# A change to a kernel

A Trainium2 kernel in Tile. Each change is traced through the code before it is run; then its result is given, and at the end why.

## The inputs

From the reference program:

~~~python
D_MODEL = 1024
BATCH = 1
SEQ = 256
DEPTH = 2
CHUNK = 64
EPS = 1e-6
CONV_CH = D_MODEL // 2
CONV_WIDTH = 31
GLA_HEADS = 4
GLA_DK = D_MODEL // 16
GLA_DV = D_MODEL // 8
GLA_GATE_RANK = 16
GLA_GATE_TAU = 16.0
FOX_HEADS = 16
FOX_HD = D_MODEL // FOX_HEADS
Q_BLOCK = 128
PEER_HEADS = 8
PEER_NKEYS = 128
PEER_N = PEER_NKEYS * PEER_NKEYS
PEER_QDIM = 256
PEER_TOPK = 16
PEER_TOKEN_BLOCK = 128
EVEN_IN = 2 * CONV_CH + 2 * GLA_HEADS * GLA_DK + 2 * GLA_HEADS * GLA_DV + GLA_GATE_RANK
ODD_IN = 3 * FOX_HEADS * FOX_HD + FOX_HEADS
DEPTH_2 = 1
N_Q_HEADS = 8
N_KV_HEADS = 2
HEAD_DIM = 64
Q_GROUP = N_Q_HEADS // N_KV_HEADS
ATT_WIDTH = N_Q_HEADS * HEAD_DIM
KV_WIDTH = N_KV_HEADS * HEAD_DIM
WINDOW = 128
ATT_BLOCK = 128
SGU_WIDTH = D_MODEL // 2
SGU_GROUPS = 8
SGU_GROUP_DIM = SGU_WIDTH // SGU_GROUPS
SGU_CHUNK = 128
N_BRANCHES = 2
IN_WIDTH = ATT_WIDTH + 2 * KV_WIDTH + 2 * SGU_WIDTH + N_BRANCHES * D_MODEL
D_FF = 256 * ((8 * D_MODEL // 3 + 255) // 256)
def setup_inputs(seed=0):
    out = dict(first_inputs(seed))
    for name, value in second_inputs(seed + 1).items():
        if name != "x":
            out[name + "_2"] = value
    return out
def setup_inputs(seed=0):
    import zlib
    import numpy as np
    out = dict(_drawn_inputs(seed))
    spreads = {}
    factors = {'ev_conv_ln_b': 4.533,
     'ev_gate_b': 2.918,
     'od_q_norm_g': 4.445,
     'od_k_norm_g': 4.658,
     'ffn_norm': 3.79,
     'q_norm_2': 8.0,
     'k_norm_2': 8.0,
     'sinks_2': 115.264,
     'sgu_norm_2': 5.371,
     'conv_b_2': 4.786,
     'b_s_2': 3.157,
     'ffn_norm_2': 2.836}
    for name, (base, spread) in spreads.items():
        noise = np.random.default_rng([zlib.crc32(name.encode()), seed]).standard_normal(out[name].shape)
        drawn = base * np.exp(spread * noise) if base else spread * noise
        out[name] = jnp.asarray(drawn.astype(out[name].dtype))
    for name, factor in factors.items():
        out[name] = (out[name] * factor).astype(out[name].dtype)
    return out
~~~

## The kernel

This version passes the check below. Parts that the changes do not touch are left out, as marked.

~~~python
from collections import deque
from contextlib import ExitStack
import numpy as np
import concourse.bass as bass
import concourse.tile as tile
from concourse import mybir
from concourse._compat import with_exitstack
F32 = mybir.dt.float32
F32R = mybir.dt.float32r
BF16 = mybir.dt.bfloat16
I32 = mybir.dt.int32
U32 = mybir.dt.uint32
AF = mybir.ActivationFunctionType
OP = mybir.AluOpType
AX = mybir.AxisListType
PSUM = bass.MemoryType.PSUM
P = 128
S = 256
D = 1024
KD = 8
EPS = 1e-6
NEG = -1e30
NFF = 22
NUP = 44
CONVW = 31
NCAND = 50
NCH = 128
LEVELS = (32, 16, 8, 4, 2, 1)
ACT_HOT = 3
G_COST = 1500
E_SLACK = 2000
CONV_PE = 8
U_SLACK = 1500
def _cols(v):
    return np.asarray(v).reshape(-1, P).T
def _blk_t(w):
    c = w.shape[1] // P
    return w.reshape(KD, P, c, P).transpose(2, 1, 0, 3).reshape(c, P, KD * P)
def _layout_cols():
    names = [("ev_norm", 8), ("od_norm", 8), ("ffn0", 8), ("ffn1", 8), ("mix2", 8), ("ffn2", 8),
             ("convw", 4 * CONVW), ("convb", 4), ("lng", 4), ("lnb", 4), ("glag", 1),
             ("odq", 1), ("odk", 1), ("q2", 1), ("k2", 1), ("sinks", 8),
             ("cw2", 3 * NUP), ("cb2", NUP), ("fgb", 16)]
    off, at = {}, 0
    for n, w in names:
        off[n] = (at, w)
        at += w
    return off, at
COLS, NCOLS = _layout_cols()
def _head_perm():
    order = []
    for i in range(4):
        for h in (i, i + 4):
            order.extend(range(h * 64, (h + 1) * 64))
    return np.array(order)
def _constants():
    i = np.arange(P)
    ident = np.eye(P, dtype=np.float32)
    ones = np.ones((P, P), np.float32)
# ... lines 60 to 71 left out
    qi = i[:, None]
    kj = np.arange(2 * P)[None, :]
    dist = qi + P - kj
    valid = (dist >= 0) & (dist < P)
    slopes = np.exp2(-8.0 * (np.arange(8, dtype=np.float32) + 1.0) / 8)
    alibi = np.where(valid[:, None, :], -slopes[None, :, None] * dist[:, None, :].astype(np.float32), NEG)
    sel = np.zeros((P, 16, P), np.float32)
    for h in range(16):
        sel[h, h, :] = 1.0
    return {
        "c_base": np.concatenate([ident, ones, bd64, upper, tri64, iota, causal], 1).astype(np.float32),
        "c_lmask": lmask,
        "c_alibi": alibi.astype(np.float32).reshape(P, 8 * 2 * P),
        "c_sel": sel[:16].reshape(16, 16 * P),
    }
def _pairs():
    out = []
    for a in range(16):
        for b in range(16):
            if (a + 1) * (b + 1) <= 16:
                out.append((a, b))
    return out
assert len(_pairs()) == NCAND
def host_layout(v):
# ... lines 96 to 98 left out
    def rep(a, n):
        return np.broadcast_to(np.asarray(a).reshape(1, -1), (P, n))
    two = lambda a: np.concatenate([a, a]).reshape(P, 1)
    parts = {
# ... lines 103 to 105 left out
        "convw": v["ev_conv_w"][0].reshape(CONVW, 4, P).transpose(2, 1, 0).reshape(P, 4 * CONVW),
        "convb": _cols(v["ev_conv_b"][0]), "lng": _cols(v["ev_conv_ln_g"][0]),
        "lnb": _cols(v["ev_conv_ln_b"][0]), "glag": _cols(v["ev_gla_norm_g"][0]),
        "odq": two(v["od_q_norm_g"][0]), "odk": two(v["od_k_norm_g"][0]),
        "q2": two(v["q_norm_2"][0]), "k2": two(v["k_norm_2"][0]),
# ... lines 111 to 150 left out
STREAM = [("s_even", 28), ("s_wq0", 16), ("s_u0", NCH), ("s_v0", NCH), ("s_odd", 32), ("s_wq1", 16),
          ("s_u1", NCH), ("s_v1", NCH), ("s_mix2", 46), ("s_up", NUP), ("s_down", NFF)]
class Background:
    def __init__(self):
        self.q = deque()
        self.credit = 0.0
    def add(self, gen):
        self.q.append(gen)
    def _one(self):
        try:
            return next(self.q[0])
        except StopIteration:
            self.q.popleft()
            return 0.0
    def run(self, ns):
        if not self.q:
            self.credit = 0.0
            return
        self.credit += ns
        while self.q and self.credit > 0:
            self.credit -= self._one()
    def drain(self):
        while self.q:
            self._one()
        self.credit = 0.0
class Flow:
    def __init__(self):
        self.active = []
    def add(self, gen):
        self.active.append(gen)
    def step(self):
        self.active = [g for g in self.active if next(g, self) is not self]
    def drain(self):
        while self.active:
            self.step()
class Stream:
    def __init__(self, nc, pool, aps, raw, parts, look):
        self.nc, self.pool, self.aps = nc, pool, aps
        self.raw_n, self.parts_n, self.look = raw, parts, look
        self.raws, self.split = deque(), deque()
        self.i_dma = self.i_split = self.i_use = 0
        self.n = len(aps)
    def _dma(self):
        t = self.pool.tile([P, D], F32, tag="w_raw", name="w_raw", bufs=self.raw_n)
        self.nc.sync.dma_start(t, self.aps[self.i_dma])
        self.raws.append(t)
        self.i_dma += 1
    def _split(self):
        nc = self.nc
        while self.i_dma < min(self.n, self.i_split + self.raw_n):
            self._dma()
        raw = self.raws.popleft()
        hi = self.pool.tile([P, D], F32R, tag="w_hi", name="w_hi", bufs=self.parts_n)
        lo = self.pool.tile([P, D], F32R, tag="w_lo", name="w_lo", bufs=self.parts_n)
        nc.scalar.activation(hi, raw, AF.Copy)
        nc.vector.tensor_sub(lo, raw, hi.bitcast(F32))
        self.split.append((hi, lo))
        self.i_split += 1
    def prime(self):
        while self.i_split < min(self.n, self.i_use + self.look):
            self._split()
    def get(self):
        self.i_use += 1
        while self.i_split < min(self.n, self.i_use + self.look):
            self._split()
        return self.split.popleft()
@with_exitstack
def body(ctx: ExitStack, tc: tile.TileContext, a, out, phases=(0, 6)):
    nc = tc.nc
    ctx.enter_context(tc.manual_schedule())
    base = ctx.enter_context(tc.tile_pool(name="base", bufs=1))
    ring = ctx.enter_context(tc.tile_pool(name="ring", bufs=1))
    psum = ctx.enter_context(tc.tile_pool(name="psum", bufs=1, space=PSUM))
    def pj(name="pj"):
        return psum.tile([P, 512], F32, tag="pj", name=name, bufs=2)
    def pa(name="pa"):
        return psum.tile([P, 512], F32, tag="pa", name=name, bufs=2)
    def acc(i, name="acc"):
        return psum.tile([P, 512], F32, tag=f"acc{i}", name=f"{name}{i}")
    xT = base.tile([P, KD, S], F32, name="xT")
    cols = base.tile([P, NCOLS], F32, name="cols")
    cb = base.tile([P, 7 * P], F32, name="cb")
    epst = base.tile([P, 1], F32, name="epst")
    for k in range(0, KD, 2):
        nc.sync.dma_start(xT[:, k:k + 2], a["xT"][:, k:k + 2])
    nc.scalar.dma_start(cb, a["c_base"])
    nc.scalar.dma_start(cols, a["colp"])
    scr = base.tile([P, 1], F32, name="scr")
    nc.vector.memset(epst, EPS)
    ident, ones, bd64, upper, tri64, iota, causal = [cb[:, i * P:(i + 1) * P] for i in range(7)]
    def col(name, i=0, n=1):
        at, w = COLS[name]
        assert i + n <= w
        return cols[:, at + i:at + i + n]
    aps = []
    for name, n in STREAM:
        for i in range(n):
            aps.append(a[name][i])
    st = Stream(nc, ring, aps, raw=3, parts=3, look=2)
    bg = Background()
    flow = Flow()
    def mm(o, l, r, start, stop):
        nc.tensor.matmul(o, l, r, start=start, stop=stop, skip_group_check=True)
    def mm3(o, l, r, start, stop):
        mm(o, l[0], r[0], start, False)
        mm(o, l[0], r[1], False, False)
        mm(o, l[1], r[0], False, stop)
    def split_to(hi, lo, src):
        nc.scalar.activation(hi, src, AF.Copy)
        nc.vector.tensor_sub(lo, src, hi.bitcast(F32))
    def new_h(pool):
        return (pool.tile([P, KD, S], F32R, name="h_hi", tag="h_hi"),
                pool.tile([P, KD, S], F32R, name="h_lo", tag="h_lo"))
    def preload(func):
        nc.scalar.activation(scr, epst, func)
    def bcast_rows(o, src):
        nc.tensor.transpose(o, src.to_broadcast([P, P]), ident)
    def norm_h(pool, gain, room=None):
        h = new_h(pool)
        if room is None:
            room = pool.tile([P, KD, S], F32, name="n_room")
        ps = pa("n_ps")
        for k in range(KD):
            nc.scalar.activation(room[:, k], xT[:, k], AF.Square)
            for tb in range(2):
                mm(ps[:, tb:tb + 1], room[:, k, tb * P:(tb + 1) * P], ones[:, 0:1], k + tb == 0, k == KD - 1)
        rs = base.tile([P, 2], F32, name="n_rs", tag="n_rs")
        nc.scalar.activation(rs, ps[:, 0:2], AF.Sqrt, bias=epst, scale=1.0 / D)
        nc.vector.reciprocal(rs, rs)
        rb = pa("n_rb")
        for tb in range(2):
            bcast_rows(rb[:, tb * P:(tb + 1) * P], rs[:, tb:tb + 1])
        if st.i_use == 0:
            st.prime()
        for k in range(KD + 1):
            if k < KD:
                nc.vector.scalar_tensor_tensor(room[:, k], xT[:, k], col(gain, k), rb[:, :S],
                                               op0=OP.mult, op1=OP.mult)
                nc.scalar.activation(h[0][:, k], room[:, k], AF.Copy)
            if k > 0:
                nc.vector.tensor_sub(h[1][:, k - 1], room[:, k - 1], h[0][:, k - 1].bitcast(F32))
        return h
    def proj_t(h, o, ks=tuple(range(KD)), w=None, w_off=0):
        if w is None:
            w = st.get()
        for k in ks:
            wk = [t[:, w_off + k * P:w_off + (k + 1) * P] for t in w]
            mm3(o, wk, [t[:, k] for t in h], k == ks[0], k == ks[-1])
    def out_proj(y, ks=tuple(range(KD))):
        for n in range(KD):
            ps = pj("wo")
            proj_t(y, ps[:, :S], ks)
            residual(n, ps[:, :S])
            if n == KD - 3:
                preload(AF.Sqrt)
    def proj_small(h, w, o, m):
        for k in range(KD):
            wk = [t[:, k * m:(k + 1) * m] for t in w]
            mm3(o, wk, [t[:, k] for t in h], k == 0, k == KD - 1)
    def residual(n, ps):
        nc.vector.tensor_add(xT[:, n], xT[:, n], ps)
    def even():
        with ExitStack() as es:
            sp = es.enter_context(tc.tile_pool(name="ev", bufs=1))
            tp = es.enter_context(tc.tile_pool(name="ev_t", bufs=2))
            gw = sp.tile([P, KD * 16], F32, name="glrw")
            gw2 = sp.tile([17, S], F32, name="gw2")
            lmask = sp.tile([P, 7, P], F32, name="lmask")
            nc.gpsimd.dma_start(gw, a["glrw"])
            nc.gpsimd.dma_start(gw2, a["gw2"])
            nc.gpsimd.dma_start(lmask, a["c_lmask"].rearrange("p (l t) -> p l t", l=7))
            h = norm_h(sp, "ev_norm")
            f2 = lambda t: t.rearrange("p a b -> p (a b)")
            y = (sp.tile([P, KD, S], F32R, name="y_hi"), sp.tile([P, KD, S], F32R, name="y_lo"))
            ub = sp.tile([P, 4, 30 + S], F32, name="ub")
            yc = sp.tile([P, 4, S], F32, name="yc")
            yp = sp.tile([P, 4, S], F32, name="yp")
            nc.vector.memset(ub[:, :, 0:30], 0.0)
            kT = sp.tile([P, 2, S], F32, name="kT")
            qT = sp.tile([P, 2, S], F32, name="qT")
            bT = sp.tile([P, 2, S], F32, name="bT")
            vn = sp.tile([P, 2, 512], F32, name="vn")
            sr = sp.tile([P, 4, S], F32, name="sr")
            eb = sp.tile([P, 2, S], F32, name="eb")
            qe = sp.tile([P, 2, S], F32, name="qe")
            kd = sp.tile([P, 2, S], F32, name="kd")
            kdn = sp.tile([P, 2, S], F32, name="kdn")
            stt = sp.tile([P, 2, 3, P], F32, name="state")
            zs = [sp.tile([P, 2, S], F32, name=f"z{half}") for half in LEVELS]
            def decays():
                gws = (sp.tile([P, KD * 16], F32R, name="gws_h"), sp.tile([P, KD * 16], F32R, name="gws_l"))
                split_to(gws[0], gws[1], gw)
                yield
                glr = sp.tile([17, S], F32, name="glr")
                nc.vector.memset(glr, 1.0)
                ps = pa("glr_ps")
                proj_small(h, gws, ps[:16, :S], 16)
                yield
                nc.scalar.activation(glr[:16], ps[:16, :S], AF.Copy)
                yield
                la = sp.tile([P, 2, S], F32, name="la")
                ps = pa("z_ps")
                for tb in range(2):
                    mm(ps[:, tb * S:(tb + 1) * S], glr[:, tb * P:(tb + 1) * P], gw2, tb == 0, tb == 1)
                yield
                zab = tp.tile([P, 512], F32, name="zab", tag="t512")
                nc.scalar.activation(zab, ps, AF.Abs)
                nc.scalar.activation(zab, zab, AF.Exp, scale=-1.0)
                nc.scalar.activation(zab, zab, AF.Ln, bias=1.0)
                nc.vector.scalar_tensor_tensor(f2(la), ps, 0.0, zab, op0=OP.min, op1=OP.subtract)
                yield
                ps = pa("b_ps")
                for p in range(2):
                    for tb in range(2):
                        mm(ps[:, p * S + tb * P:p * S + (tb + 1) * P], la[:, tb, p * P:(p + 1) * P], tri64,
                           p + tb == 0, p + tb == 2)
                yield
                nc.vector.tensor_copy(f2(bT), ps)
                yield
            def conv(c):
                nc.vector.tensor_scalar(yc[:, c], ub[:, c, CONV_PE:CONV_PE + S], col("convw", c * CONVW + CONV_PE),
                                        col("convb", c), op0=OP.mult, op1=OP.add)
                yield 300
                for j in range(CONV_PE + 1, CONVW):
                    nc.vector.scalar_tensor_tensor(yc[:, c], ub[:, c, j:j + S], col("convw", c * CONVW + j),
                                                   yc[:, c], op0=OP.mult, op1=OP.add)
                    yield 400
            def conv_pe(c, pe):
                for j in range(CONV_PE):
                    dg = tp.tile([P, P], F32, name="dg", tag="dg", bufs=4)
                    nc.scalar.activation(dg, ident, AF.Copy, scale=col("convw", c * CONVW + j))
                    mm(pe, dg, ub[:, c, j:j + S], j == 0 and c % 2 == 0, j == CONV_PE - 1)
                    if j % 2:
                        yield
                nc.scalar.activation(yp[:, c], pe, AF.Copy)
            flow.add(decays())
            pe = [acc(2, "pe"), acc(3, "pe")]
            for c in range(4):
                pv = pj("aval")
                proj_t(h, pv[:, :S])
                flow.step()
                bg.run(E_SLACK)
                pg = pj("agate")
                proj_t(h, pg[:, :S])
                sg = tp.tile([P, S], F32, name="sg", tag="t256")
                nc.scalar.activation(sg, pg[:, :S], AF.Sigmoid)
                nc.vector.tensor_mul(ub[:, c, 30:], pv[:, :S], sg)
                bg.add(conv(c))
                flow.add(conv_pe(c, pe[c // 2][:, (c % 2) * S:(c % 2 + 1) * S]))
                flow.step()
                bg.run(E_SLACK)
            for t, scale in ((kT, 1.0), (qT, 0.125)):
                for p in range(2):
                    ps = pj("kq")
                    proj_t(h, ps[:, :S])
                    nc.scalar.activation(t[:, p], ps[:, :S], AF.Copy, scale=scale)
                    flow.step()
                    bg.run(E_SLACK)
            flow.drain()
            def levels():
                nc.scalar.activation(f2(eb), f2(bT), AF.Exp)
                b4 = f2(bT).rearrange("p (c t) -> p c t", t=64)
                nc.vector.tensor_sub(f2(kd).rearrange("p (c t) -> p c t", t=64),
                                     b4[:, :, 63:64].to_broadcast([P, 8, 64]), b4)
                nc.scalar.activation(f2(kd), f2(kd), AF.Exp)
                nc.vector.tensor_mul(f2(qe), f2(qT), f2(eb))
                nc.vector.tensor_mul(f2(kd), f2(kd), f2(kT))
                yield
                ps = pa("kd_ps")
                for tb in range(2):
                    for p in range(2):
                        nc.tensor.transpose(ps[:, tb * S + p * P:tb * S + (p + 1) * P],
                                            kd[:, p, tb * P:(tb + 1) * P], ident)
                nc.scalar.activation(f2(kdn), ps, AF.Copy)
                v4 = lambda t, half: f2(t).rearrange("p (b s t) -> p b s t", s=2, t=half)
                for half, z in zip(LEVELS, zs):
                    nb = 512 // (2 * half)
                    bb = f2(bT).rearrange("p (b t) -> p b t", t=2 * half)
                    nc.vector.tensor_sub(f2(z).rearrange("p (b t) -> p b t", t=2 * half), bb,
                                         bb[:, :, half - 1:half].to_broadcast([P, nb, 2 * half]))
                    zz = v4(z, half)
                    nc.scalar.activation(zz[:, :, 0], zz[:, :, 0], AF.Exp, scale=-1.0)
                    nc.scalar.activation(zz[:, :, 1], zz[:, :, 1], AF.Exp)
                    if half in (16, 4):
                        yield
                yield
                for half, z in zip(LEVELS, zs):
                    zz = v4(z, half)
                    nc.vector.tensor_mul(zz[:, :, 0], zz[:, :, 0], v4(kT, half)[:, :, 0])
                    nc.vector.tensor_mul(zz[:, :, 1], zz[:, :, 1], v4(qT, half)[:, :, 1])
                    if half in (16, 4):
                        yield
            flow.add(levels())
            va = [acc(0, "va"), acc(1, "va")]
            for j in range(4):
                w = st.get()
                for kk in range(2):
                    k = 2 * j + kk
                    for tb in range(2):
                        hk = [t[:, k, tb * P:(tb + 1) * P] for t in h]
                        mm3(va[tb], hk, [t[:, kk * 512:(kk + 1) * 512] for t in w], k == 0, k == KD - 1)
                flow.step()
                bg.run(E_SLACK)
            for tb in range(2):
                nc.scalar.activation(vn[:, tb], va[tb], AF.Copy)
            flow.drain()
            def states():
                for c in range(3):
                    tb, r = divmod(c, 2)
                    ps = pa("s_ps")
                    for p in range(2):
                        for e in range(2):
                            hd = 2 * p + e
                            mm(ps[e * 64:(e + 1) * 64, p * P:(p + 1) * P],
                               kdn[r * 64:(r + 1) * 64, tb, hd * 64:(hd + 1) * 64],
                               vn[r * 64:(r + 1) * 64, tb, hd * P:(hd + 1) * P], p == 0, True)
                    for p in range(2):
                        if c == 0:
                            nc.vector.tensor_copy(stt[:, p, 0], ps[:, p * P:(p + 1) * P])
                        else:
                            nc.vector.scalar_tensor_tensor(stt[:, p, c], stt[:, p, c - 1],
                                                           eb[:, p, c * 64 + 63:c * 64 + 64],
                                                           ps[:, p * P:(p + 1) * P], op0=OP.mult, op1=OP.add)
                    yield
            zl = [(z, z) for z in zs] + [(kT, qT)]
            oT = [acc(0, "oT"), acc(1, "oT")]
            started = set()
            def inner(hd, tb):
                p, e = divmod(hd, 2)
                pr = slice(e * 64, (e + 1) * 64)
                ts = slice(tb * P, (tb + 1) * P)
                pm = [pj("pm"), pa("pm")] if tb else [acc(2, "pm"), acc(3, "pm")]
                for l, (za, zb) in enumerate(zl):
                    mm(pm[l // 4][:, (l % 4) * P:(l % 4 + 1) * P], za[pr, p, ts], zb[pr, p, ts],
                       l % 4 == 0, True)
                yield
                sm = tp.tile([P, 7, P], F32, name="sm", tag="sm", bufs=3)
                nc.vector.tensor_mul(f2(sm[:, :4]), pm[0], f2(lmask[:, :4]))
                nc.vector.tensor_mul(f2(sm[:, 4:]), pm[1][:, :3 * P], f2(lmask[:, 4:]))
                yield
                for l in range(7):
                    mm(oT[p][:, e * S + tb * P:e * S + (tb + 1) * P], vn[:, tb, hd * P:(hd + 1) * P], sm[:, l],
                       p not in started, l == 6)
                    started.add(p)
                for c in (2 * tb, 2 * tb + 1):
                    if c > 0:
                        mm(oT[p][:, e * S + c * 64:e * S + (c + 1) * 64], stt[pr, p, c - 1],
                           qe[pr, p, c * 64:(c + 1) * 64], False, True)
                yield
            flow.add(states())
            for hd in range(4):
                ps = pj("r")
                proj_t(h, ps[:, :S])
                nc.scalar.activation(sr[:, hd], ps[:, :S], AF.Silu)
                flow.step()
                bg.run(2000)
                for tb in range(2):
                    flow.add(inner(hd, tb))
                    flow.step()
                    bg.run(2000)
            preload(AF.Sqrt)
            flow.drain()
            ps = pa("o_ps")
            for p in range(2):
                sq = tp.tile([P, 512], F32, name="osq", tag="t512")
                nc.scalar.activation(sq, oT[p], AF.Square)
                for i in range(4):
                    mm(ps[:, 4 * p + i:4 * p + i + 1], sq[:, i * P:(i + 1) * P], ones[:, 0:1], p + i == 0, True)
            rs = tp.tile([P, 8], F32, name="ors", tag="ors")
            nc.scalar.activation(rs, ps[:, 0:8], AF.Sqrt, bias=epst, scale=1.0 / P)
            nc.vector.reciprocal(rs, rs)
            bg.run(3000)
            for p in range(2):
                rb = acc(2 + p, "rb")
                for i in range(4):
                    bcast_rows(rb[:, i * P:(i + 1) * P], rs[:, 4 * p + i:4 * p + i + 1])
                g = f2(sr[:, 2 * p:2 * p + 2])
                nc.vector.tensor_mul(g, g, rb)
                t = tp.tile([P, 512], F32, name="oy", tag="t512")
                nc.vector.scalar_tensor_tensor(t, oT[p], col("glag"), g, op0=OP.mult, op1=OP.mult)
                split_to(f2(y[0][:, 4 + 2 * p:6 + 2 * p]), f2(y[1][:, 4 + 2 * p:6 + 2 * p]), t)
            bg.drain()
            nc.vector.tensor_add(f2(yc), f2(yc), f2(yp))
            st2 = tp.tile([P, 4], F32, name="cst", tag="cst")
            ps = pa("mu_ps")
            for c in range(4):
                for tb in range(2):
                    mm(ps[:, tb:tb + 1], yc[:, c, tb * P:(tb + 1) * P], ones[:, 0:1], c + tb == 0, c == 3)
            nc.vector.tensor_scalar(st2[:, 0:2], ps[:, 0:2], 1.0 / 512, None, op0=OP.mult)
            mb = pa("mu_b")
            for tb in range(2):
                bcast_rows(mb[:, tb * P:(tb + 1) * P], st2[:, tb:tb + 1])
            sq = sp.tile([P, 4, S], F32, name="csq")
            ps = pa("var_ps")
            for c in range(4):
                nc.vector.tensor_sub(yc[:, c], yc[:, c], mb[:, :S])
                nc.scalar.activation(sq[:, c], yc[:, c], AF.Square)
                for tb in range(2):
                    mm(ps[:, tb:tb + 1], sq[:, c, tb * P:(tb + 1) * P], ones[:, 0:1], c + tb == 0, c == 3)
            nc.scalar.activation(st2[:, 2:4], ps[:, 0:2], AF.Sqrt, bias=epst, scale=1.0 / 512)
            preload(AF.Silu)
            nc.vector.reciprocal(st2[:, 2:4], st2[:, 2:4])
            rb = pa("rs_b")
            for tb in range(2):
                bcast_rows(rb[:, tb * P:(tb + 1) * P], st2[:, 2 + tb:3 + tb])
            for c in range(4):
                nc.vector.tensor_mul(yc[:, c], yc[:, c], rb[:, :S])
                nc.scalar.activation(sq[:, c], yc[:, c], AF.Silu, scale=col("lng", c), bias=col("lnb", c))
                split_to(y[0][:, c], y[1][:, c], sq[:, c])
            out_proj(y, (4, 5, 6, 7, 0, 1, 2, 3))
    def peer(l):
        with ExitStack() as es:
            sp = es.enter_context(tc.tile_pool(name=f"pe{l}", bufs=1))
            tp = es.enter_context(tc.tile_pool(name=f"pe_t{l}", bufs=2))
            X = sp.tile([P, NCH, S], F32, name="X")
            NT = 12
            tail = X.rearrange("p c t -> p (c t)")
            cur = [NCH * S]
            def carve(n):
                cur[0] -= n
                return tail[:, cur[0]:cur[0] + n]
            qT = carve(16 * S).rearrange("p (b t) -> p b t", b=16)
            keys = carve(16 * P)
            sc = carve(32 * P).rearrange("p (b t n) -> p b t n", b=16, t=2)
            sc2 = [carve(P) for _ in range(2)]
            v16 = carve(512).rearrange("p (t e h r) -> p t e h r", t=2, e=2, h=8)
            i16 = carve(512).rearrange("p (t e h r) -> p t e h r", t=2, e=2, h=8)
            iu = carve(512).bitcast(U32).rearrange("p (t e h r) -> p t e h r", t=2, e=2, h=8)
            cand = carve(16 * NCAND).rearrange("p (g n) -> p g n", n=NCAND)
            pay = carve(16 * NCAND).rearrange("p (g n) -> p g n", n=NCAND)
            cand2 = [carve(NCAND) for _ in range(2)]
# ... lines 582 to 593 left out
            routed = sp.tile([P, 4, S], F32, name="routed")
            e1T, ne1T, e2T, gT = [routed[:, i] for i in range(4)]
            def topk(b, tb):
                e, hd = b % 2, b // 2
                s, s2 = sc[:, b, tb], sc2[tb]
                vv, ii = v16[:, tb, e, hd], iu[:, tb, e, hd]
                nc.vector.max(vv[:, 0:8], s)
                nc.vector.match_replace(s2, vv[:, 0:8], s, -3.0e38)
                nc.vector.max(vv[:, 8:16], s2)
                yield 600
                nc.vector.max_index(ii[:, 0:8], vv[:, 0:8], s)
                nc.vector.max_index(ii[:, 8:16], vv[:, 8:16], s2)
                yield 400
            def route():
                nc.vector.tensor_copy(i16.rearrange("p t e h r -> p (t e h r)"),
                                      iu.rearrange("p t e h r -> p (t e h r)"))
                nc.vector.tensor_scalar(i16[:, :, 0].rearrange("p t h r -> p t (h r)"),
                                        i16[:, :, 0].rearrange("p t h r -> p t (h r)"), 128.0, None, op0=OP.mult)
                yield 600
                for src, dst in ((v16, cand), (i16, pay)):
                    for tb in range(2):
# ... lines 615 to 627 left out
                        assert at + 8 == NCAND
                        yield 1200
                for g in range(16):
                    c2 = cand2[g % 2]
# ... lines 632 to 635 left out
                    nc.vector.max_index(pu[:, g, 8:16], gv[:, g, 8:16], c2)
                    yield 650
                nc.vector.tensor_copy(pf, pu)
                for g in range(16):
                    eq = eqt[g % 2]
                    nc.vector.tensor_tensor(eq, iota[:, 0:NCAND].unsqueeze(1).to_broadcast([P, 16, NCAND]),
                                            pf[:, g].unsqueeze(2).to_broadcast([P, 16, NCAND]), op=OP.is_equal)
                    nc.vector.tensor_tensor(eq, eq, pay[:, g].unsqueeze(1).to_broadcast([P, 16, NCAND]), op=OP.mult)
                    nc.vector.tensor_reduce(ef[:, g], eq, axis=AX.X, op=OP.add)
                    yield 2700
                nc.vector.tensor_copy(gsum, gv[:, :, 0])
                nc.vector.tensor_sub(gv, gv, gsum.unsqueeze(2).to_broadcast([P, 16, 16]))
                nc.scalar.activation(gv, gv, AF.Exp)
                nc.vector.tensor_reduce(gsum, gv, axis=AX.X, op=OP.add)
                nc.vector.reciprocal(gsum, gsum)
                nc.vector.tensor_mul(gv, gv, gsum.unsqueeze(2).to_broadcast([P, 16, 16]))
                yield 1200
                ef2 = ef.rearrange("p g r -> p (g r)")
                nc.vector.tensor_copy(ei, ef2)
                nc.vector.tensor_single_scalar(ei, ei, 7, op=OP.arith_shift_right)
                nc.vector.tensor_copy(e1, ei)
                nc.vector.scalar_tensor_tensor(e2, e1, -128.0, ef2, op0=OP.mult, op1=OP.add)
                yield 900
                gv2 = gv.rearrange("p g r -> p (g r)")
                for src, dst in ((e1, e1T), (e2, e2T), (gv2, gT)):
                    ps = pa("rt")
                    for tb in range(2):
                        nc.tensor.transpose(ps[:, tb * P:(tb + 1) * P], src[:, tb * P:(tb + 1) * P], ident)
                    nc.vector.tensor_copy(dst, ps[:, :S])
                nc.vector.tensor_scalar(ne1T, e1T, -1.0, None, op0=OP.mult)
                yield 1400
            done = {"c": 0, "t": 0}
            GT = 4
            def gates():
                def onehots(t0):
                    o1 = tp.tile([P, GT, P], F32, name="o1", tag="o1")
                    o2 = tp.tile([P, GT, P], F32, name="o2", tag="o2")
                    for i in range(GT):
                        t = t0 + i
                        if i < ACT_HOT:
                            nc.scalar.activation(o1[:, i], iota, AF.Abs, bias=ne1T[:, t:t + 1])
                        else:
                            nc.vector.tensor_scalar(o1[:, i], iota, e1T[:, t:t + 1], None, op0=OP.is_equal)
                        nc.vector.tensor_scalar(o2[:, i], iota, e2T[:, t:t + 1], gT[:, t:t + 1],
                                                op0=OP.is_equal, op1=OP.mult)
                    if ACT_HOT:
                        f = o1[:, 0:ACT_HOT].rearrange("p a b -> p (a b)")
                        nc.scalar.activation(f, f, AF.Relu, bias=1.0, scale=-1.0)
                    return o1, o2
                def products(o1, o2):
                    g = pa("g")
                    for i in range(GT):
                        mm(g[:, i * P:(i + 1) * P], o1[:, i], o2[:, i], i == 0, i == GT - 1)
                    return g
                def put(t0, g):
                    gt = g.rearrange("p (t c) -> p c t", t=GT)
                    c = done["c"]
                    if c > 0:
                        nc.vector.tensor_mul(X[:, 0:c, t0:t0 + GT], gt[:, 0:c], X[:, 0:c, t0:t0 + GT])
                    if c < NCH:
                        nc.vector.tensor_copy(X[:, c:NCH, t0:t0 + GT], gt[:, c:NCH])
                    done["t"] = t0 + GT
# ... lines 698 to 707 left out
            def score(b):
                ps = pa("sc_ps")
                for tb in range(2):
                    mm(ps[:, tb * P:(tb + 1) * P], qT[:, b, tb * P:(tb + 1) * P], keys[:, b * P:(b + 1) * P],
                       tb == 0, tb == 1)
                nc.scalar.activation(sc[:, b].rearrange("p t n -> p (t n)"), ps[:, :S], AF.Copy)
                for tb in range(2):
                    bg.add(topk(b, tb))
# ... lines 716 to 725 left out
            for c in range(NCH):
# ... lines 727 to 734 left out
                if td > 0:
                    gl = tp.tile([P, S], F32, name="gl", tag="gl")
# ... lines 737 to 742 left out
            def wsplit(c):
                j = c % KD
                wh, wl = h[0][:, j:j + 2], h[1][:, j:j + 2]
                split_to(wh.rearrange("p a b -> p (a b)"), wl.rearrange("p a b -> p (a b)"),
                         X[:, c:c + 2].rearrange("p a b -> p (a b)"))
                wq.append((wh, wl))
# ... lines 749 to 762 left out
    def odd():
        with ExitStack() as es:
            sp = es.enter_context(tc.tile_pool(name="od", bufs=1))
            tp = es.enter_context(tc.tile_pool(name="od_t", bufs=2))
            h = norm_h(sp, "od_norm")
            fw = sp.tile([P, KD * 16], F32, name="fzw")
            nc.gpsimd.dma_start(fw, a["fzw"])
            sel = sp.tile([16, 16, P], F32, name="sel")
            nc.gpsimd.dma_start(sel, a["c_sel"].rearrange("p (h t) -> p h t", h=16))
            fws = (sp.tile([P, KD * 16], F32R, name="fws_h"), sp.tile([P, KD * 16], F32R, name="fws_l"))
# ... lines 773 to 778 left out
            z = sp.tile([P, 2, 16], F32, name="fz")
            for tb in range(2):
                nc.vector.tensor_add(z[:, tb], ps[:, tb * 16:(tb + 1) * 16], col("fgb", 0, 16))
            zab = sp.tile([P, 2, 16], F32, name="fzab")
# ... lines 783 to 785 left out
            lf = sp.tile([P, 2, 16], F32, name="lf")
# ... lines 787 to 789 left out
            vn = sp.tile([P, 2, D], F32, name="vn")
# ... lines 791 to 806 left out
            cq = sp.tile([P, 2, 16], F32, name="cq")
            nc.vector.tensor_copy(f2(cq), ps[:, 0:32])
            nck = sp.tile([16, S], F32, name="nck")
            nc.vector.tensor_scalar(nck, ps[0:16, 64:64 + S], -1.0, None, op0=OP.mult)
            qk = sp.tile([P, 16, S], F32, name="qk")
            sq = sp.tile([P, 16, S], F32, name="qk_sq")
# ... lines 813 to 827 left out
            y = (sp.tile([P, KD, S], F32R, name="y_hi"), sp.tile([P, KD, S], F32R, name="y_lo"))
            for b in range(8):
                po = acc(2 + b % 2, "po")
                for e in range(2):
# ... lines 832 to 840 left out
                    mx = tp.tile([P, 4], F32, name="mx", tag="mx", bufs=4)
                    pb = tp.tile([P, 3, P], F32, name="pb", tag="pb", bufs=3)
# ... lines 843 to 857 left out
                    pts = tp.tile([P, 3, P], F32, name="pts", tag="pts", bufs=3)
# ... lines 859 to 868 left out
    def mix2():
        with ExitStack() as es:
            sp = es.enter_context(tc.tile_pool(name="m2", bufs=1))
            tp = es.enter_context(tc.tile_pool(name="m2_t", bufs=2))
            h = norm_h(sp, "mix2")
            alibi = sp.tile([P, 8, S], F32, name="alibi")
            nc.gpsimd.dma_start(alibi, a["c_alibi"].rearrange("p (h t) -> p h t", h=8))
            sgug = sp.tile([P, 512], F32, name="sgug")
            nc.gpsimd.dma_start(sgug, a["sgug"])
            wsT = sp.tile([P, 8, P], F32, name="wsT")
            nc.gpsimd.dma_start(wsT, a["wsT"].rearrange("p (g t) -> p g t", g=8))
            bs = sp.tile([1, 8, P], F32, name="bs")
# ... lines 881 to 884 left out
            qk = sp.tile([P, 5, S], F32, name="qk")
            sq = sp.tile([P, 5, S], F32, name="qk_sq")
# ... lines 887 to 891 left out
            vn = sp.tile([P, 2, P], F32, name="vn")
# ... lines 893 to 899 left out
            sv = sp.tile([P, 2, 512], F32, name="sv")
# ... lines 901 to 914 left out
            su = sp.tile([P, 4, S], F32, name="su")
# ... lines 916 to 919 left out
            ssq = sp.tile([P, 2], F32, name="ssq")
            for tb in range(2):
                t = tp.tile([P, 512], F32, name="svsq", tag="t512")
# ... lines 923 to 937 left out
            ya = (sp.tile([P, 4, S], F32R, name="ya_hi"), sp.tile([P, 4, S], F32R, name="ya_lo"))
            yg = (sp.tile([P, 4, S], F32R, name="yg_hi"), sp.tile([P, 4, S], F32R, name="yg_lo"))
            ys = sp.tile([P, 4, S], F32, name="ys")
# ... lines 941 to 950 left out
            def attend(b):
                po = acc(2 + b % 2, "po")
                for e in range(2):
# ... lines 954 to 961 left out
                    mx = tp.tile([P, 6], F32, name="mx", tag="mx", bufs=4)
                    pb = tp.tile([P, 3, P], F32, name="pb", tag="pb", bufs=3)
# ... lines 964 to 979 left out
                    pts = tp.tile([P, 3, P], F32, name="pts", tag="pts", bufs=3)
# ... lines 981 to 986 left out
            gt = sp.tile([P, 16, S], F32, name="gt")
# ... lines 988 to 1012 left out
    def mlp():
        with ExitStack() as es:
            sp = es.enter_context(tc.tile_pool(name="ml", bufs=1))
            tp = es.enter_context(tc.tile_pool(name="ml_t", bufs=2))
            h = norm_h(sp, "ffn2")
            m = (sp.tile([P, NFF, S], F32R, name="m_hi"), sp.tile([P, NFF, S], F32R, name="m_lo"))
            def conv(ps, b):
                z = tp.tile([P, S], F32, name="z", tag="z", bufs=4)
                w = lambda j: col("cw2", 3 * b + j)
                nc.scalar.activation(z, ps[:, :S], AF.Identity, scale=w(2), bias=col("cb2", b))
                for j in (1, 0):
                    s = 2 - j
                    nc.vector.scalar_tensor_tensor(z[:, s:], ps[:, :S - s], w(j), z[:, s:], op0=OP.mult, op1=OP.add)
                return z
            for i in range(NFF):
# ... lines 1028 to 1032 left out
                sg = tp.tile([P, S], F32, name="sg", tag="sg")
# ... lines 1034 to 1052 left out
def kernel(**inputs):
    import concourse.bacc as bacc
    from concourse.bass_utils import run_bass_kernel_spmd
    arrays = host_layout(inputs)
    nc = bacc.Bacc("TRN2", target_bir_lowering=False, num_devices=1)
    aps = {k: nc.dram_tensor(f"in_{k}", x.shape, F32, kind="ExternalInput").ap() for k, x in arrays.items()}
    out = nc.dram_tensor("out_xT", (P, KD, S), F32, kind="ExternalOutput").ap()
    with tile.TileContext(nc) as tc:
        body(tc, aps, out)
    r = run_bass_kernel_spmd(nc, [{f"in_{k}": x for k, x in arrays.items()}], core_ids=[0])
    y = r.results[0]["out_xT"]
    return np.ascontiguousarray(y.transpose(2, 1, 0).reshape(1, S, D))
~~~

## The check

Each version is built for the chip and then run in the instruction-level simulator with its race detector on. The run must end, and the outputs must be finite and agree with the reference within bounds. A version can fail by a data race, a semaphore race, a deadlock, NaN or inf, wrong values, a read of memory that it has not written, or a refusal by the build. The simulator fills memory that was never written with NaN and refuses most reads of bytes that still belong to an earlier tile. Tile gives a tile its slot at its first write; tiles of one tag take their slots in the order in which the code first writes them, while other ready work may be reordered; a deadlock over slots is found when the kernel is built.

## Change 1, to the kernel above

~~~diff
--- before.py
+++ after.py
@@ -290,16 +290,16 @@
             if k > 0:
                 nc.vector.tensor_sub(h[1][:, k - 1], room[:, k - 1], h[0][:, k - 1].bitcast(F32))
         return h
-    def proj_t(h, o, ks=tuple(range(KD)), w=None, w_off=0):
+    def proj_t(h, o, ks=tuple(range(KD)), w=None, w_off=0, first=True, last=True):
         if w is None:
             w = st.get()
         for k in ks:
             wk = [t[:, w_off + k * P:w_off + (k + 1) * P] for t in w]
-            mm3(o, wk, [t[:, k] for t in h], k == ks[0], k == ks[-1])
-    def out_proj(y, ks=tuple(range(KD))):
-        for n in range(KD):
+            mm3(o, wk, [t[:, k] for t in h], first and k == ks[0], last and k == ks[-1])
+    def out_proj(y, n0=0):
+        for n in range(n0, KD):
             ps = pj("wo")
-            proj_t(y, ps[:, :S], ks)
+            proj_t(y, ps[:, :S])
             residual(n, ps[:, :S])
             if n == KD - 3:
                 preload(AF.Sqrt)
@@ -497,6 +497,65 @@
                         mm(oT[p][:, e * S + c * 64:e * S + (c + 1) * 64], stt[pr, p, c - 1],
                            qe[pr, p, c * 64:(c + 1) * 64], False, True)
                 yield
+            def head_norm(p):
+                ps = pa("o_ps")
+                sq = tp.tile([P, 512], F32, name="osq", tag="t512")
+                nc.scalar.activation(sq, oT[p], AF.Square)
+                yield
+                for i in range(4):
+                    mm(ps[:, i:i + 1], sq[:, i * P:(i + 1) * P], ones[:, 0:1], i == 0, True)
+                rs = tp.tile([P, 4], F32, name="ors", tag="ors")
+                nc.scalar.activation(rs, ps[:, 0:4], AF.Sqrt, bias=epst, scale=1.0 / P)
+                nc.vector.reciprocal(rs, rs)
+                yield
+                rb = pa("rb")
+                for i in range(4):
+                    bcast_rows(rb[:, i * P:(i + 1) * P], rs[:, i:i + 1])
+                g = f2(sr[:, 2 * p:2 * p + 2])
+                nc.vector.tensor_mul(g, g, rb)
+                t = tp.tile([P, 512], F32, name="oy", tag="t512")
+                nc.vector.scalar_tensor_tensor(t, oT[p], col("glag"), g, op0=OP.mult, op1=OP.mult)
+                nc.scalar.activation(f2(y[0][:, 4 + 2 * p:6 + 2 * p]), t, AF.Copy)
+                yield
+                nc.vector.tensor_sub(f2(y[1][:, 4 + 2 * p:6 + 2 * p]), t,
+                                     f2(y[0][:, 4 + 2 * p:6 + 2 * p]).bitcast(F32))
+                yield
+            def layer_norm():
+                st2 = tp.tile([P, 4], F32, name="cst", tag="cst")
+                nc.vector.tensor_add(f2(yc), f2(yc), f2(yp))
+                yield
+                ps = pa("mu_ps")
+                for c in range(4):
+                    for tb in range(2):
+                        mm(ps[:, tb:tb + 1], yc[:, c, tb * P:(tb + 1) * P], ones[:, 0:1], c + tb == 0, c == 3)
+                nc.vector.tensor_scalar(st2[:, 0:2], ps[:, 0:2], 1.0 / 512, None, op0=OP.mult)
+                yield
+                mb = pa("mu_b")
+                for tb in range(2):
+                    bcast_rows(mb[:, tb * P:(tb + 1) * P], st2[:, tb:tb + 1])
+                sq = sp.tile([P, 4, S], F32, name="csq")
+                for c in range(4):
+                    nc.vector.tensor_sub(yc[:, c], yc[:, c], mb[:, :S])
+                    nc.scalar.activation(sq[:, c], yc[:, c], AF.Square)
+                yield
+                ps = pa("var_ps")
+                for c in range(4):
+                    for tb in range(2):
+                        mm(ps[:, tb:tb + 1], sq[:, c, tb * P:(tb + 1) * P], ones[:, 0:1], c + tb == 0, c == 3)
+                nc.scalar.activation(st2[:, 2:4], ps[:, 0:2], AF.Sqrt, bias=epst, scale=1.0 / 512)
+                nc.vector.reciprocal(st2[:, 2:4], st2[:, 2:4])
+                yield
+                rb = pa("rs_b")
+                for tb in range(2):
+                    bcast_rows(rb[:, tb * P:(tb + 1) * P], st2[:, 2 + tb:3 + tb])
+                for c in range(4):
+                    nc.vector.tensor_mul(yc[:, c], yc[:, c], rb[:, :S])
+                    nc.scalar.activation(sq[:, c], yc[:, c], AF.Silu, scale=col("lng", c), bias=col("lnb", c))
+                yield
+                nc.scalar.activation(f2(y[0][:, 0:4]), f2(sq), AF.Copy)
+                yield
+                nc.vector.tensor_sub(f2(y[1][:, 0:4]), f2(sq), f2(y[0][:, 0:4]).bitcast(F32))
+                yield
             flow.add(states())
             for hd in range(4):
                 ps = pj("r")
@@ -504,60 +563,30 @@
                 nc.scalar.activation(sr[:, hd], ps[:, :S], AF.Silu)
                 flow.step()
                 bg.run(2000)
+                if hd == 2:
+                    bg.drain()
+                    flow.add(layer_norm())
                 for tb in range(2):
                     flow.add(inner(hd, tb))
                     flow.step()
                     bg.run(2000)
+                if hd == 2:
+                    flow.add(head_norm(0))
             preload(AF.Sqrt)
+            flow.step()
+            flow.step()
+            flow.add(head_norm(1))
+            flow.step()
+            flow.step()
+            po = [pj("wo") for _ in range(2)]
+            ws = [st.get() for _ in range(2)]
+            for n in range(2):
+                proj_t(y, po[n][:, :S], (0, 1, 2, 3), w=ws[n], last=False)
             flow.drain()
-            ps = pa("o_ps")
-            for p in range(2):
-                sq = tp.tile([P, 512], F32, name="osq", tag="t512")
-                nc.scalar.activation(sq, oT[p], AF.Square)
-                for i in range(4):
-                    mm(ps[:, 4 * p + i:4 * p + i + 1], sq[:, i * P:(i + 1) * P], ones[:, 0:1], p + i == 0, True)
-            rs = tp.tile([P, 8], F32, name="ors", tag="ors")
-            nc.scalar.activation(rs, ps[:, 0:8], AF.Sqrt, bias=epst, scale=1.0 / P)
-            nc.vector.reciprocal(rs, rs)
-            bg.run(3000)
-            for p in range(2):
-                rb = acc(2 + p, "rb")
-                for i in range(4):
-                    bcast_rows(rb[:, i * P:(i + 1) * P], rs[:, 4 * p + i:4 * p + i + 1])
-                g = f2(sr[:, 2 * p:2 * p + 2])
-                nc.vector.tensor_mul(g, g, rb)
-                t = tp.tile([P, 512], F32, name="oy", tag="t512")
-                nc.vector.scalar_tensor_tensor(t, oT[p], col("glag"), g, op0=OP.mult, op1=OP.mult)
-                split_to(f2(y[0][:, 4 + 2 * p:6 + 2 * p]), f2(y[1][:, 4 + 2 * p:6 + 2 * p]), t)
-            bg.drain()
-            nc.vector.tensor_add(f2(yc), f2(yc), f2(yp))
-            st2 = tp.tile([P, 4], F32, name="cst", tag="cst")
-            ps = pa("mu_ps")
-            for c in range(4):
-                for tb in range(2):
-                    mm(ps[:, tb:tb + 1], yc[:, c, tb * P:(tb + 1) * P], ones[:, 0:1], c + tb == 0, c == 3)
-            nc.vector.tensor_scalar(st2[:, 0:2], ps[:, 0:2], 1.0 / 512, None, op0=OP.mult)
-            mb = pa("mu_b")
-            for tb in range(2):
-                bcast_rows(mb[:, tb * P:(tb + 1) * P], st2[:, tb:tb + 1])
-            sq = sp.tile([P, 4, S], F32, name="csq")
-            ps = pa("var_ps")
-            for c in range(4):
-                nc.vector.tensor_sub(yc[:, c], yc[:, c], mb[:, :S])
-                nc.scalar.activation(sq[:, c], yc[:, c], AF.Square)
-                for tb in range(2):
-                    mm(ps[:, tb:tb + 1], sq[:, c, tb * P:(tb + 1) * P], ones[:, 0:1], c + tb == 0, c == 3)
-            nc.scalar.activation(st2[:, 2:4], ps[:, 0:2], AF.Sqrt, bias=epst, scale=1.0 / 512)
-            preload(AF.Silu)
-            nc.vector.reciprocal(st2[:, 2:4], st2[:, 2:4])
-            rb = pa("rs_b")
-            for tb in range(2):
-                bcast_rows(rb[:, tb * P:(tb + 1) * P], st2[:, 2 + tb:3 + tb])
-            for c in range(4):
-                nc.vector.tensor_mul(yc[:, c], yc[:, c], rb[:, :S])
-                nc.scalar.activation(sq[:, c], yc[:, c], AF.Silu, scale=col("lng", c), bias=col("lnb", c))
-                split_to(y[0][:, c], y[1][:, c], sq[:, c])
-            out_proj(y, (4, 5, 6, 7, 0, 1, 2, 3))
+            for n in range(2):
+                proj_t(y, po[n][:, :S], (4, 5, 6, 7), w=ws[n], first=False)
+                residual(n, po[n][:, :S])
+            out_proj(y, n0=2)
     def peer(l):
         with ExitStack() as es:
             sp = es.enter_context(tc.tile_pool(name=f"pe{l}", bufs=1))
~~~

### Trace

1. The diff, hunk by hunk.
 - `proj_t` gains `first`, `last`. They gate the start and stop flags of `mm3`.
 - `out_proj(y, n0=0)` loses its `ks` order and begins at `n0`.
 - New generators `head_norm(p)` (4 yields) and `layer_norm()` (7 yields) use tag `pa` (2 banks), `t512`, `ors` (now [P,4]), `cst`, `csq`, and write `y`.
 - The `hd` loop: at `hd == 2`, `bg.drain()` and `layer_norm` are added, then `head_norm(0)`.
 - The tail: two steps, `head_norm(1)`, two steps, then `po` (two `pj` tiles), `ws` (two `st.get()` results, tags `w_hi`/`w_lo`, 3 slots each), half projections, `flow.drain()`, second halves, `out_proj(y, n0=2)`.
 - The serial norm code is removed, with its use of `acc2`/`acc3` for `rb`.

2. Flow timetable. `step()` advances every active generator in list order. Let Ahb be `inner(h, b)`.
 - hd=0: states c0; then c1, A00 s1; then c2, A00 s2, A01 s1.
 - hd=1: states ends, A00 s3, A01 s2; then A01 s3, A10 s1; then A10 s2, A11 s1.
 - hd=2: A10 s3, A11 s2. Then `bg.drain()`, LN added. Next step: A11 s3, LN s1, A20 s1. Next: LN s2, A20 s2, A21 s1. HN0 is added.
 - hd=3: LN s3, A20 s3, A21 s2, HN0 s1. Next: LN s4, A21 s3, HN0 s2, A30 s1. Next: LN s5, HN0 s3, A30 s2, A31 s1.
 - Tail: LN s6, HN0 s4, A30 s3, A31 s2; then LN s7, A31 s3. HN1 is added and gets s1, then s2.

3. Is `oT[p]` complete before `head_norm` reads it? `oT[0]` holds heads 0 and 1; A11 s3 falls two steps before HN0 s1. `oT[1]` needs A31 s3, which precedes HN1 s1. The matmuls that still run into `oT[1]` during HN0 are in another bank than `oT[0]`. Both reads follow complete sums.

4. Is the layer norm fed? LN s1 reads `yc` and `yp`. By `bg.drain()` all `conv(c)` are finished, and `conv_pe` finished before the `flow.drain()` after the kq loop. `st2[:, 0:2]` is written in s2 before the broadcast in s3, and `st2[:, 2:4]` in s4 before s5. `csq` is written in s3, overwritten in s5 by Silu, copied in s6. `y[:, 0:4]` has both halves by s7, ahead of the first half projection.

5. Do `pa` slots jam? `ps = pa("o_ps")` in HN s1 is first written in s2 and read there. Every LN tile is written and read inside one step. Only the `pa` tile of an `inner` with tb=1 lives across a step. In hd=3's first step that is A21's tile, with `mb` as the second; `mb` is read at once. In the last hd=3 step, `rs_b` and `rb` are each finished with before A31's. At most two are live, so the two slots suffice.

6. Do `pj` slots jam? A31's `pj` is read in A31 s2, before `po` is written. `po` then takes both banks, and in the drain only HN1 s3 and s4 remain, which use `pa`. Nothing asks for a third `pj` until `residual(0, ...)` has been coded.

7. Accumulation. For each `po[n]`, k=0 has start true (`first` defaults true), k=3 has stop false, then k=4..7 run with `first=False` and stop at 7. The two groups are in different banks, so the second start does not clear the bits of the first; the Trainium skill's PSUM page limits that clearing to the bank and quadrants written. In `head_norm`, `i == 0` starts and columns 1 to 3 find cleared bits and overwrite. Sums are sound. `t512` (2 slots) holds `osq` then `oy` of one head pair at a time; `sm` is unchanged.

8. The stream slots. `Stream(... raw=3, parts=3, look=2)`. Indices used before the tail: 8 for aval/agate, 4 for kq, 4 for va, 4 for r, total 20. Thus `ws[0]` is index 20 and `ws[1]` is index 21.
 - `get()` for index 20: `self.i_use` becomes 21, and splitting goes on while `i_split < 23`. Indices 0 to 22 are split. Index 22 takes the slot of 19, whose matmuls (the `r` projection of hd=3) are already coded.
 - `get()` for index 21: `i_use` becomes 22, splitting until `i_split` is 24. Index 23 is split now. With 3 slots, it takes the slot of 23 − 3 = 20, which is `ws[0]`.
 Who has read `ws[0]` at this point? Nobody: both calls stand in `ws = [st.get() for _ in range(2)]`, ahead of every `proj_t`.

9. What must happen before index 23 can be written? `nc.scalar.activation(hi, raw, AF.Copy)` waits until tile 20 is released, and a tile is released after all its accessors. The last accessors of tile 20 are the matmuls of `proj_t(y, po[0][:, :S], (4, 5, 6, 7), w=ws[0], first=False)`, which are coded after `flow.drain()`.
 Those matmuls read `y[0][:, 6:8]` and `y[1][:, 6:8]`. They are written by HN1 s3 (`nc.scalar.activation(f2(y[0][:, 4 + 2 * p:6 + 2 * p]), t, AF.Copy)`) and HN1 s4 (vector subtract). HN1 has only reached s2; s3 and s4 are run inside `flow.drain()`.
 So on ScalarE the order is: split copy of index 23, then HN1's copy into `y`. The Trainium skill's PSUM page states the ScalarE and VectorE queues are strict FIFO. The chain is: split copy 23 waits for PE's second half on tile 20; that half waits for HN1's ScalarE copy; that copy stands behind split copy 23. The cycle closes.

10. Is there a way out? Could other work be reordered? The body enters `tc.manual_schedule()`, and the structure of generators only makes sense if engine order follows code order. Whether ScalarE's HN1 copy could be hoisted above the split is the one uncertainty. The lo half has the same shape on VectorE: `tensor_sub(lo, ...)` for index 23 precedes HN1's multiplications by `rb` and its subtract.
 Would the end of the stream spare it? No: `s_even` has 28 entries and the stream continues, so `min(self.n, ...)` does not cut the split short.

11. Contrast with the earlier use. Previously each `get()` was followed by all matmuls of its tile before the next `get()`; the split at a `get` then reuses the previous tile's slot. Holding two results while look is 2 needs four parts (20, 21, 22, 23) in three slots.

12. Remaining places. `out_proj(y, n0=2)` uses indices 22 to 27, so the count of 28 still agrees. The `preload(AF.Sqrt)` at n=5 remains. Operands: the new ScalarE and VectorE reads are of SBUF or one PSUM tensor, and the F32R writes mirror `split_to`. The omitted `_constants`, `host_layout`, `attend`, `gates`, `route`, `mix2`, `mlp` and `odd` lines do not decide this.

13. Weighing. Data flow, PSUM groups and the `pa`/`pj` rotations come out right. The slot wait of step 9 is met on the code's own order independent of timing, and it is of the kind found while building. The forecast is a deadlock over `w_hi`/`w_lo` slots.

Verdict before the run: it deadlocks (chance of passing: 7 in 100).

### Result

The version deadlocked.

~~~text
DeadlockException: Deadlock detected!
Tile w_hi_1336 (needed by I-1338, InstActivation from kernel.py::205) is waiting for a slot of tag 'w_hi' (without tag= or offset=, a tile's tag is its name) of pool 'ring' (bufs=3); all of that tag's slots are held by w_hi_1084, w_hi_1169, w_hi_1330.
Tile w_raw_1401 (needed by I-1402, InstDMACopy from kernel.py::195) is waiting for a slot of tag 'w_raw' (without tag= or offset=, a tile's tag is its name) of pool 'ring' (bufs=3); all of that tag's slots are held by w_raw_1167, w_raw_1328, w_raw_1334.
If the tiles on a line above must be live at the same time, raise bufs= for their tag or give some of them another tag.
  line 1089, in kernel: with tile.TileContext(nc) as tc:
~~~

## Trying a fix

Steps 8 to 11 found this. By recount, w_hi_1336 is index 23; holders w_hi_1084, w_hi_1169 and w_hi_1330 are indices 20, 21 and 22. The w_raw_1401 line follows from the stuck split. Holding two results allows one split ahead, so look must be 1 there.

~~~diff
--- before.py
+++ after.py
@@ -580,5 +580,7 @@
             flow.step()
             po = [pj("wo") for _ in range(2)]
+            st.look -= 1
             ws = [st.get() for _ in range(2)]
+            st.look += 1
             for n in range(2):
                 proj_t(y, po[n][:, :S], (0, 1, 2, 3), w=ws[n], last=False)
~~~

With look 1, the get for index 20 splits nothing and the get for 21 splits only 22, into the slot of 19, whose matmuls are coded. Indices 23 and 24 are split at the next get, after both second halves. No SBUF is added, whereas parts=4 would add 8 KiB per partition beside the large X. The remaining risk is a hidden fault in the new interleaving; the printed slot rotations and accumulation groups look sound. Chance of passing: 90 in 100.

The patched version passed the check.

The run confirms that the patch cures the slot cycle in the check; it was not run on a chip. The cause's "look must be 1 there" is too strong: a fourth slot would also count out, though its space was not tested. With nothing coded between the two calls, the lower look only moves index 23's split behind the half projections, giving up that prefetch. The printed lines show no other place to mend.

## Why change 1 failed

The deciding rule is that a tile's slot is free only after all its accessors. With three slots, holding 20 and 21 leaves room for index 22 alone, and index 23 needs ScalarE work coded behind its own split. The rule comes from how Tile releases tiles, and the order from the code, which `tc.manual_schedule()` keeps here: the build did not move the later ScalarE work ahead of the split. Before the change, out_proj coded every matmul of one result before its next get().

On a chip. The build stops while the instructions are being ordered, so no program exists and nothing reaches a chip.

The trace in hindsight. The forecast was right. Steps 8 and 9 decided it, and both hold: twenty indices are used before the tail, index 23 wants the slot of 20, and the release of 20 depends on ScalarE work coded later. Step 10 left one doubt, whether the `y` copy could be hoisted above the split; the deadlock settles that it was not. The same step's cycle on VectorE over `w_lo` is not named by the message and stays unshown. Step 11's word on earlier `get()` calls holds for the printed calls; other callers are left out. The timetable and the `pa` and `pj` counts recount correctly, and the patched version keeps those lines.

To carry over. When a change takes several tiles from a prefetching ring before using the first, add the held tiles to the look-ahead and compare with the slots. Then, where the engine's order is fixed as by `tc.manual_schedule()` here, check whether the work that frees the oldest tile needs instructions coded after the blocked prefetch on the same engine.
